# A change to a kernel

A Trainium2 kernel in Tile. Each change is traced through the code before it is run; then its result is given, and at the end why.

## The inputs

From the reference program:

~~~python
D_MODEL = 1024
BATCH = 1
SEQ = 512
DEPTH = 2
CHUNK = 64
N_MIXERS = 2
N_HEADS = 16
HEAD_DIM = D_MODEL // N_HEADS
IDX_HEADS = 8
IDX_DIM = 64
TOPK_MAX = 256
Q_BLOCK = 128
ROPE_THETA = 10000.0
SSM_GROUP = 16
N_GROUPS = D_MODEL // SSM_GROUP
SSM_STATE = 64
D_FF = 2816
CONV_W = 3
EPS = 1e-6
NEG = -1e30
N_ATTN = (DEPTH + 1) // 2
N_SSM = DEPTH // 2
IN_COLS = 3 * D_MODEL + IDX_HEADS * IDX_DIM + IDX_DIM + IDX_HEADS
kernel_name = "chunk_causal_dsa_s5_hybrid"
_drawn_inputs = setup_inputs
def setup_inputs(seed: int = 0) -> dict:
    key = jax.random.key(seed)
    ks = jax.random.split(key, 32)
    D = D_MODEL
    f32 = jnp.float32
    nrm = lambda k, shape, s: jax.random.normal(k, shape, f32) * s
    x = nrm(ks[0], (BATCH, SEQ, D), 1.0)
    c = nrm(ks[1], (BATCH, D), 1.0)
    offsets = jax.random.randint(ks[2], (BATCH, 1), 0, 4096, dtype=jnp.int32)
    positions = (offsets + jnp.arange(SEQ, dtype=jnp.int32)[None, :]).astype(jnp.int32)
    n_idx = jnp.arange(SSM_STATE, dtype=f32)
    return {
        "x": x,
        "c": c,
        "positions": positions,
        "ada_w": nrm(ks[3], (DEPTH, D, 6 * D), 0.5 * D ** -0.5),
        "ada_b": nrm(ks[4], (DEPTH, 6 * D), 0.02),
        "norm_mix": 1.0 + nrm(ks[5], (DEPTH, D), 0.02),
        "norm_ffn": 1.0 + nrm(ks[6], (DEPTH, D), 0.02),
        "attn_w_in": nrm(ks[7], (N_ATTN, D, IN_COLS), D ** -0.5),
        "attn_q_gain": 1.0 + nrm(ks[8], (N_ATTN, HEAD_DIM), 0.02),
        "attn_k_gain": 1.0 + nrm(ks[9], (N_ATTN, HEAD_DIM), 0.02),
        "attn_w_out": nrm(ks[10], (N_ATTN, D, D), D ** -0.5),
        "ssm_a_re": -0.5 * jnp.exp(nrm(ks[11], (N_SSM, N_GROUPS, SSM_STATE), 0.05)),
        "ssm_a_im": math.pi * n_idx + nrm(ks[12], (N_SSM, N_GROUPS, SSM_STATE), 0.05),
        "ssm_log_dt": jax.random.uniform(ks[13], (N_SSM, N_GROUPS), f32, math.log(1e-3), math.log(1e-1)),
        "ssm_b_re": nrm(ks[14], (N_SSM, N_GROUPS, SSM_STATE, SSM_GROUP), (2 * SSM_GROUP) ** -0.5),
        "ssm_b_im": nrm(ks[15], (N_SSM, N_GROUPS, SSM_STATE, SSM_GROUP), (2 * SSM_GROUP) ** -0.5),
        "ssm_c_re": nrm(ks[16], (N_SSM, N_GROUPS, SSM_GROUP, SSM_STATE), SSM_STATE ** -0.5),
        "ssm_c_im": nrm(ks[17], (N_SSM, N_GROUPS, SSM_GROUP, SSM_STATE), SSM_STATE ** -0.5),
        "ssm_d": nrm(ks[18], (N_SSM, D), 1.0),
        "ssm_w_glu": nrm(ks[19], (N_SSM, D, 2 * D), D ** -0.5),
        "ffn_w_up": nrm(ks[20], (DEPTH, D, 2 * D_FF), D ** -0.5),
        "ffn_conv_w": nrm(ks[21], (DEPTH, CONV_W, 2 * D_FF), CONV_W ** -0.5),
        "ffn_conv_b": nrm(ks[22], (DEPTH, 2 * D_FF), 0.02),
        "ffn_w_down": nrm(ks[23], (DEPTH, D_FF, D), D_FF ** -0.5),
    }
def setup_inputs(seed=0):
    import zlib
    import numpy as np
    out = dict(_drawn_inputs(seed))
    spreads = {}
    factors = {'norm_mix': 8.0,
     'norm_ffn': 6.197,
     'attn_q_gain': 8.0,
     'attn_k_gain': 8.0,
     'ssm_a_re': 64.0,
     'ssm_a_im': 36.752,
     'ssm_log_dt': 42.792,
     'ssm_b_re': 51.272,
     'ssm_b_im': 48.576,
     'ssm_c_re': 52.368,
     'ssm_c_im': 49.304,
     'ffn_conv_b': 6.877}
    for name, (base, spread) in spreads.items():
        noise = np.random.default_rng([zlib.crc32(name.encode()), seed]).standard_normal(out[name].shape)
        drawn = base * np.exp(spread * noise) if base else spread * noise
        out[name] = __import__('jax').numpy.asarray(drawn.astype(out[name].dtype))
    for name, factor in factors.items():
        out[name] = (out[name] * factor).astype(out[name].dtype)
    return out
~~~

## The kernel

This version passes the check below. Parts that the changes do not touch are left out, as marked.

~~~python
import math
from contextlib import ExitStack
import numpy as np
import concourse.bass as bass
import concourse.tile as tile
from concourse import mybir
from concourse._compat import with_exitstack
F32 = mybir.dt.float32
F32R = mybir.dt.float32r
BF = mybir.dt.bfloat16
I32 = mybir.dt.int32
AF = mybir.ActivationFunctionType
ALU = mybir.AluOpType
AX = mybir.AxisListType
PSUM = bass.MemoryType.PSUM
P = 128
# ... lines 17 to 39 left out
class Op:
    __slots__ = ("e", "m", "fn", "a", "k", "outs", "ins", "dma", "ready")
    def __init__(self, e, m, fn, a, k, dma):
# ... lines 43 to 47 left out
        if acc is not None:
            self.outs.append(acc)
# ... lines 50 to 72 left out
def took(op, alone=False):
    out, ins = op.outs[0], op.ins
    n = max(size(v) for v in (out, *ins[:1]))
    if op.e == "PE":
# ... lines 77 to 108 left out
    if op.e == "S":
# ... lines 110 to 130 left out
class Alt:
    def __init__(self, *ops):
        self.ops = ops
class Task:
    __slots__ = ("gen", "prio", "ops", "cond", "n", "ready", "name", "alts")
class Sched:
    def __init__(self):
        self.now = 0.0
        self.free = {e: 0.0 for e in ("PE", "V", "S", "G", "SP")}
# ... lines 140 to 148 left out
    def spawn(self, gen, prio):
        t = Task()
        self.n += 1
        t.gen, t.prio, t.ops, t.cond, t.n, t.ready, t.name, t.alts = gen, prio, None, None, self.n, 0.0, gen.__name__, ()
        self.tasks.append(t)
        self.advance(t)
    def region(self, ap):
# ... lines 156 to 174 left out
        if 1 < many <= 128:
            at = [lo]
            for s, c in dims:
                at = [a + s * i for a in at for i in range(c)]
            parts = tuple((a, a + run) for a in sorted(at))
        return ap.tensor.name, (p0, p0 + cnt, lo, hi, parts)
    def when(self, op):
        t = 0.0
        for aps, i in ((op.ins, 1), (op.outs, 2)):
            for ap in aps:
                name, g = self.region(ap)
                for h, v in self.rec.get(name, {}).items():
                    at = max(0.0 if op.e == v[2] == "PE" else v[0], v[1] if i == 2 else 0.0)
                    if at > t and self.meet(g, h):
                        t = at
# ... lines 190 to 211 left out
    def advance(self, t):
        while True:
# ... lines 214 to 219 left out
            if callable(r):
                if r():
                    continue
                t.cond, t.ops = r, None
                return
            t.alts = r.ops if isinstance(r, Alt) else ()
            t.ops = [t.alts[0]] if t.alts else [r] if isinstance(r, Op) else list(r)
            if not t.ops:
                continue
            t.cond = None
            t.ready = max([self.now] + [self.when(o) for o in t.ops])
# ... lines 231 to 235 left out
    def issue(self, t):
        for op in t.ops:
# ... lines 238 to 242 left out
            busy, lat = took(op, len(t.ops) == 1)
            if f == "S" and not op.dma and self.funcs is not None:
# ... lines 245 to 259 left out
            if op is t.ops[0]:
                self.now = max(self.now, start)
            self.done(op, end)
            self.log.append((start, end, f, op.m, op.outs[0].tensor.name, t.name))
            op.fn(*op.a, **op.k)
        t.ops = None
        self.advance(t)
    def behind(self, e, prio=5):
        return max(self.free[e], self.now) + sum(took(o)[0] for t in self.tasks if t.ops and t.ops[0].e == e
                                                 and t.ready < self.now + 1.5 and self.prio(t) < prio for o in t.ops)
    def prio(self, t):
        return t.prio() if callable(t.prio) else t.prio
    def run(self):
        while self.tasks:
# ... lines 274 to 283 left out
            for t in self.tasks:
                if t.ops:
                    per.setdefault(t.ops[0].e, []).append((max(t.ready, self.held(t.ops[0])), self.prio(t), t.n, t, None))
            for t in self.tasks:
                if t.ops:
                    for op in t.alts[1:]:
                        e, p = t.ops[0].e, (self.prio(t), t.n)
                        behind = max(self.free[e], t.ready, self.held(t.ops[0]))
                        for r, q, n, u, _ in per[e]:
                            if (q, n) < p and r < behind + 1.0:
                                behind += sum(took(o)[0] for o in u.ops)
                        if max(self.free[op.e], t.ready, self.held(op)) + took(op)[0] < behind + took(t.ops[0])[0]:
                            per.setdefault(op.e, []).append((max(t.ready, self.held(op)), *p, t, op))
            for e, ts in per.items():
                at = max(self.free[e], min(r for r, *_ in ts))
                if e == "G":
                    first = min((p for _, p, _, t, op in per.get("V", ()) if t.ready <= at and shares_port(op or t.ops[0])),
                                default=99)
                    ts = [c for c in ts if c[1] <= first or not shares_port(c[4] or c[3].ops[0])
                          or self.free["V"] >= at + took(c[4] or c[3].ops[0])[0]]
                    if not ts:
                        continue
                    at = max(self.free[e], min(r for r, *_ in ts))
                _, _, go, op = min((p, n, t, op) for r, p, n, t, op in ts if r <= at + 0.02)
                if best is None or at < best[0]:
                    best = (at, e, go, op)
# ... lines 310 to 314 left out
            at, e, go, op = best
            if op is not None:
                go.ops = [op]
            if e == "PE" and self.warm and at - self.free[e] > 1.6:
                self.warm(at)
            self.issue(go)
class Res:
# ... lines 322 to 327 left out
    def get(self, name, shape=None, dtype=F32):
# ... lines 329 to 331 left out
        at = self.slots.pop(0)
        ap = self.pool.tile(shape or [P, self.cols], dtype, tag=self.tag, bufs=self.n, name=name)
        self.s.rec[ap.tensor.name] = {(0, P, 0, 1 << 40, ()): [at, 0.0, ""]}
        return ap
    def put(self, *tiles):
        for ap in tiles:
            self.used -= 1
            assert self.used >= 0
            self.slots.append(self.s.last(ap.tensor.name))
@with_exitstack
def tile_kernel(ctx: ExitStack, tc, t, out):
    nc = tc.nc
    Z = Sched()
    V, S, G, PE, SP = (Engine(k, e) for k, e in (
        ("V", nc.vector), ("S", nc.scalar), ("G", nc.gpsimd), ("PE", nc.tensor), ("SP", nc.sync)))
    families = {AF.Silu: "silu", AF.Exp: "exp", AF.Gelu_apprx_tanh: "gelu", AF.Sigmoid: "sigmoid"}
# ... lines 348 to 351 left out
    rpool = ctx.enter_context(tc.tile_pool(name="rows", bufs=1))
# ... lines 353 to 359 left out
    bank = Res(Z, psum, "bank", 8, 512)
# ... lines 361 to 365 left out
    def need(banks=0, tmps=0, quads=0):
        return lambda: (state["side"] + banks <= state["side_max"] and bank.free() >= banks
                        and tmp.free() >= tmps and quad.free() >= quads)
    def sbank(name):
        state["side"] += 1
        return bank.get(name)
    def sput(*b):
        state["side"] -= len(b)
        bank.put(*b)
# ... lines 375 to 394 left out
    def DS(dst, src):
        return S.dma_start(dst, src)
    def DM(dst, src):
        return SP.dma_start(dst, src)
    class Stream:
# ... lines 400 to 414 left out
        def splits(self):
            while self.ns < len(self.plan):
# ... lines 417 to 423 left out
                yield S.copy(wh[:, :n], raw[:, :n])
# ... lines 425 to 444 left out
    def ffn_plan(layer):
        p = []
        for half in range(2):
            p += [(t["w_up"][layer, 2 * half * HT + m], 1024) for m in range(2 * HT)]
            for ch in range(2):
                for kk in range(6):
                    i = half * HT + 2 * kk
                    n2 = min(2, HT - 2 * kk)
                    p.append((t["w_down"][layer, ch, :, i:i + n2, :].rearrange("p k n -> p (k n)"), 512 * n2))
# ... lines 454 to 469 left out
        yield need(tmps=1)
# ... lines 471 to 473 left out
    def ada_end(layer, grp, acc, brow):
        yield need(tmps=1)
        rows = tmp.get("rows")
        yield V.tensor_add(rows, acc, brow)
        tmp.put(brow)
        sput(acc)
        yield need(banks=1)
        tr = sbank("adat")
        yield [PE.transpose(tr[:, j * P:(j + 1) * P], rows[:, j * P:(j + 1) * P], ident) for j in range(4)]
# ... lines 483 to 486 left out
        sput(tr)
# ... lines 488 to 493 left out
        if layer and not grp:
            yield DM(mod_d.rearrange("v h n -> (v h) n"), rows[::32, :])
        if grp:
            vec = 3 * grp - 1
            o = vec - 2 * grp
            yield DM(gate_d[layer, grp - 1], rows[64 * o:64 * o + 64:32, :])
        tmp.put(rows)
# ... lines 501 to 506 left out
    def ada_first():
# ... lines 508 to 522 left out
        yield need(tmps=1)
# ... lines 524 to 526 left out
        for c in range(4):
            yield need(banks=1)
            acc = sbank("ada")
            for kk in range(4):
                yield lambda: (c, kk) in raws
                w = raws.pop((c, kk))
                yield [PE.matmul(acc[32 * q:32 * q + 32, :P], cond_r[:, 2 * kk + k, :],
                                 w[:, k, q // 2, (q % 2) * P:(q % 2 + 1) * P], start=(kk + k == 0),
                                 stop=(kk + k == 4), tile_position=(0, 32 * q)) for k in range(2) for q in range(4)]
                quad.put(w)
            yield need(tmps=1)
            rows = tmp.get("rows")
            yield V.tensor_add(rows[:, :P], acc[:, :P], brow[:, c])
            sput(acc)
            yield need(banks=1)
            tr = sbank("adat")
            yield PE.transpose(tr[:, :P], rows[:, :P], ident)
            tmp.put(rows)
            cs = slice(2 * c, 2 * c + 2)
            yield V.tensor_copy(mods[:, 0, 0:2, cs], tr[:, :P].rearrange("p (v h r) -> p v h r", v=2, h=2)[:, :, :, 0])
            sput(tr)
# ... lines 548 to 554 left out
    def ada_sum(layer, grp, room, on_pe=0):
        yield need(quads=3 + room)
        part = [quad.get("part") for _ in range(2)] if on_pe < KT else None
        raws = []
        acc = None
        def loads():
            for k in range(KT):
                for v in range(2):
# ... lines 563 to 565 left out
                    raws.append(r)
        spawn(loads(), 9)
        if on_pe:
            yield need(banks=1)
            acc = sbank("ada")
        for k in range(KT):
            if k < on_pe:
                yield lambda: len(raws) == 2
                yield [PE.matmul(acc[32 * (2 * v + hf):32 * (2 * v + hf) + 32, :], cond_r[:, k, :],
                                 raws[v][:, hf * 512:(hf + 1) * 512], start=(k == 0), stop=(k == KT - 1),
                                 tile_position=(0, 32 * (2 * v + hf))) for v in range(2) for hf in range(2)]
# ... lines 577 to 579 left out
            for v in range(2):
# ... lines 581 to 587 left out
                else:
                    yield S.activation(w, w, AF.Copy, scale=cond[:, k:k + 1])
# ... lines 590 to 593 left out
        if on_pe < KT:
            if not on_pe:
                yield need(banks=1)
                acc = sbank("ada")
            yield [PE.matmul(acc[32 * (2 * v + hf):32 * (2 * v + hf) + 32, :], ones, part[v][:, hf * 512:(hf + 1) * 512],
                             start=not on_pe, stop=True, tile_position=(0, 32 * (2 * v + hf)))
# ... lines 600 to 602 left out
    def mm3(o, lh, ll, rh, rl, start, stop):
        return [PE.matmul(o, lh, rh, start=start, stop=False),
                PE.matmul(o, lh, rl, start=False, stop=False),
                PE.matmul(o, ll, rh, start=False, stop=stop)]
    def gemm(nk, n, lh, ll, post, tail=4, ready=None, bready=None, mark=None, cols=None, mid=None):
# ... lines 608 to 631 left out
        tiles = []
        for b in blocks:
            if bready:
                yield lambda: bready(b)
            for k in range(main, nk):
                if ready:
                    yield lambda: ready(k)
                if (k - main) // 2 >= len(tiles):
                    tiles.append((yield from WS.get()))
# ... lines 641 to 644 left out
    def warm(at):
# ... lines 646 to 648 left out
        Z.free["PE"] = max(Z.free["PE"], Z.last(sm_a.tensor.name))
        step = 0.224 if Z.free["PE"] > 15 else 0.28
        while Z.free["PE"] + 0.5 < at:
            nc.tensor.matmul(ps[:, :P], ident, ident, start=True, stop=True)
            Z.free["PE"] += step
# ... lines 654 to 657 left out
        yield V.tensor_scalar(v, ss, scale, add, op0=ALU.mult, op1=ALU.add)
# ... lines 659 to 661 left out
    def squares(b, lo, hi):
        yield need(tmps=1)
        jk = tmp.get("jk", [P, 1024], BF)
        ss = small.tile([P, 1], F32, tag="ss", bufs=8, name="ss")
        yield S.activation(jk[:, :hi - lo], x[:, b, lo:hi], AF.Square, accum_out=ss)
# ... lines 667 to 677 left out
        yield need(quads=1)
# ... lines 679 to 681 left out
    def norm_block(b, ni, sh, H, key):
        xn = yield from norm_rows(b)
        for hf in range(2):
            yield need(banks=1, tmps=1)
            pt = sbank("nt")
            ht = tmp.get("ht", [P, 4, P])
            yield [PE.transpose(pt[:, j * P:(j + 1) * P], xn[:, (4 * hf + j) * P:(4 * hf + j + 1) * P], ident)
                   for j in range(4)]
            bs = slice(b * P, (b + 1) * P)
            for j in range(4):
                k = 4 * hf + j
                yield S.activation(ht[:, j], pt[:, j * P:(j + 1) * P], AF.Identity, scale=acol[:, ni, k:k + 1],
                                   bias=sh[:, k:k + 1])
            sput(pt)
            ks = slice(4 * hf, 4 * hf + 4)
            yield V.tensor_copy(H[:, ks, 0, bs], ht)
            yield V.tensor_sub(H[:, ks, 1, bs], ht, H[:, ks, 0, bs])
# ... lines 699 to 702 left out
    def norm_first(b, xT):
        xn = yield from norm_rows(b)
        for hf in range(2):
            yield need(banks=1)
            pt = sbank("nt")
            yield [PE.transpose(pt[:, j * P:(j + 1) * P], xn[:, (4 * hf + j) * P:(4 * hf + j + 1) * P], ident)
                   for j in range(4)]
            for i in range(2):
                dst = xT[2 * hf + i][:, :, b * P:(b + 1) * P]
                src = pt[:, 256 * i:256 * i + 256].rearrange("p (k n) -> p k n", k=2)
                yield Alt(S.copy(dst, src), V.tensor_copy(dst, src))
            sput(pt)
        quad.put(xn)
        flags.add(("xT", b))
    def mod_first(xT, H):
        for c in range(4):
            yield has(("ada0", c), *[("xT", b) for b in range(NB)])
            for i in range(2):
                k = 2 * c + i
                yield S.activation(H[:, k, 0], xT[c][:, i], AF.Identity, scale=acol[:, 0, k:k + 1],
# ... lines 723 to 730 left out
    def sincos(pool, ang, shape, tag):
        k = pool.tile(shape, F32, tag=tag + "k", bufs=1, name="sck")
        yield V.tensor_scalar(k, ang, 1.0 / TWO_PI, MAGIC, op0=ALU.mult, op1=ALU.add)
        yield V.tensor_scalar(k, k, MAGIC, None, op0=ALU.subtract)
# ... lines 735 to 740 left out
        yield S.activation(s, r, AF.Sin)
        c = pool.tile(shape, F32, tag=tag + "c", bufs=1, name="scc")
        yield S.activation(k, r, AF.Sin, scale=0.5)
# ... lines 744 to 760 left out
    def consts():
# ... lines 762 to 764 left out
        yield S.activation(cond, ccol, AF.Silu)
# ... lines 766 to 769 left out
    def tables():
# ... lines 771 to 777 left out
        for hf in range(2):
            sl = slice(hf * 32, hf * 32 + 32)
# ... lines 780 to 787 left out
    def idx_post(ci):
        def post(b, ps):
            hs = slice(4 if b == 0 else 0, 5) if ci == 0 else slice(0, 4)
# ... lines 791 to 804 left out
            if ci == 0:
                yield S.copy(m[:, 5], m[:, 4])
            yield need(banks=1)
            pt = sbank("it")
            js = range(2) if ci else range(3) if b else range(2, 3)
            yield [PE.transpose(pt[:, j * P:(j + 1) * P], m[:, 2 * j:2 * j + 2].rearrange("p h d -> p (h d)"), ident)
                   for j in js]
            tmp.put(m)
            bs = slice(b * P, (b + 1) * P)
            if b > 0:
                yield S.copy(IX["q"][ci][:, :, bs], pt[:, :256].rearrange("p (j q) -> p j q", j=2))
            if ci == 0:
                yield V.tensor_copy(IX["k"][:, bs], pt[:, 2 * P:3 * P])
            sput(pt)
            flags.add(("idx", ci, b))
        return post
    def idx_gemm(hh, hl):
# ... lines 822 to 824 left out
        for kk in range(4):
            w = []
            for ci in range(2):
                w.append((yield from WS.get()))
# ... lines 829 to 843 left out
    def topk():
        yield has(*[("idx", ci, b) for ci in range(2) for b in range(NB) if b or not ci])
        for b in range(1, NB):
# ... lines 847 to 849 left out
            for h0 in range(0, 8, 2):
                yield need(banks=2, tmps=2)
                pl = [sbank("pl") for _ in range(2)]
                rl = [tmp.get("relu") for _ in range(2)]
                qt = IX["q"][h0 // 4]
                rows = [slice(64 * e, 64 * e + 64) for e in range(2)]
                yield [PE.matmul(pl[e][:, :Wd], qt[rows[e], (h0 % 4) // 2, b * P:(b + 1) * P], IX["k"][rows[e], :Wd],
                                 start=True, stop=True) for e in range(2)]
                for e in range(2):
                    h = h0 + e
                    yield S.activation(rl[e][:, :Wd], pl[e][:, :Wd], AF.Relu, scale=0.125)
                    sput(pl[e])
# ... lines 862 to 868 left out
            for _ in range(16):
# ... lines 870 to 881 left out
    def kq_post(q):
        def post(b, ps):
# ... lines 884 to 894 left out
            for h in range(8):
                yield S.activation(sq[:, h], v[:, h], AF.Square, accum_out=ss[:, h:h + 1])
# ... lines 897 to 904 left out
            yield need(banks=1)
            pt = sbank("kt")
            yield [PE.transpose(pt[:, j * P:(j + 1) * P], m[:, 2 * j:2 * j + 2].rearrange("p h d -> p (h d)"), ident)
                   for j in range(4)]
            tmp.put(m)
            for i in range(2):
                yield S.copy(KQ[q][i][:, :, b * P:(b + 1) * P],
                             pt[:, 256 * i:256 * i + 256].rearrange("p (j q) -> p j q", j=2))
            sput(pt)
            flags.add(("kq", q, b))
        return post
    def v_post(q2):
        def post(b, ps):
            yield S.copy(VT[q2][b // 2][:, b % 2], ps)
# ... lines 919 to 921 left out
    def unit(q, b, j):
        Wd = (b + 1) * P
        bs = slice(b * P, (b + 1) * P)
# ... lines 925 to 929 left out
        yield need(banks=2, tmps=4)
        state["units"] += 1
        ps = [sbank("S") for _ in range(2)]
        s = [tmp.get("s") for _ in range(2)]
        pT = [tmp.get("pT") for _ in range(2)]
        yield [PE.matmul(ps[e][:, :Wd], qT[64 * e:64 * e + 64, j, bs], kT[64 * e:64 * e + 64, j, :Wd],
# ... lines 936 to 939 left out
        sput(*ps)
        for e in range(2):
            yield S.activation(s[e][:, :Wd], s[e][:, :Wd], AF.Exp, scale=-1.0, bias=nb_[:, e:e + 1],
# ... lines 943 to 946 left out
        for e in range(2):
            yield need(banks=1)
            pt = sbank("pt")
            yield [PE.transpose(pt[:, kb * P:(kb + 1) * P], s[e][:, kb * P:(kb + 1) * P], ident) for kb in range(b + 1)]
            tmp.put(s[e])
            yield Alt(S.copy(pT[e][:, :Wd], pt[:, :Wd]), V.tensor_copy(pT[e][:, :Wd], pt[:, :Wd]))
            sput(pt)
        yield need(banks=1)
        po = sbank("po")
        yield [PE.matmul(po[64 * e:64 * e + 64, :P],
                         VT[q // 2][kb // 2][:, kb % 2, ((h0 + e) % 8) * 64:((h0 + e) % 8 + 1) * 64],
                         pT[e][:, kb * P:(kb + 1) * P], start=(kb == 0), stop=(kb == b), tile_position=(0, 64 * e))
               for kb in range(b + 1) for e in range(2)]
        tmp.put(*pT)
        o = OT[h0 // 2]
        yield S.copy(o[:, 0, bs], po[:, :P])
        yield V.tensor_sub(o[:, 1, bs], po[:, :P], o[:, 0, bs])
        sput(po)
# ... lines 965 to 1017 left out
    def ffn(layer, Hs, then, last, hready, mid=None):
# ... lines 1019 to 1021 left out
        def up_post(m, ps):
# ... lines 1023 to 1025 left out
            yield S.activation(cv, ps, AF.Identity, scale=w[:, 2:3], bias=cb[:, layer, m:m + 1])
# ... lines 1027 to 1032 left out
            yield S.activation(cv, cv, AF.Silu)
# ... lines 1034 to 1038 left out
            yield S.copy(a[:, 0], cv)
# ... lines 1040 to 1042 left out
        def up(m, group, parts):
# ... lines 1044 to 1046 left out
            for pt in range(parts):
                for g in range(group):
                    yield lambda: hready((pt + 1) * n)
                    if pt == 0:
                        ws_.append((yield from WS.get()))
# ... lines 1052 to 1057 left out
                    for k in range(KT):
                        ws = slice(k * P, (k + 1) * P)
                        h0, h1 = Hs[:, k, 0, pt * n:(pt + 1) * n], Hs[:, k, 1, pt * n:(pt + 1) * n]
                        yield [PE.matmul(o, wh[:, ws], h0, start=(k == 0), stop=False),
                               PE.matmul(o, wh[:, ws], h1, start=False, stop=False),
                               PE.matmul(o, wl[:, ws], h0, start=False, stop=(k == KT - 1))]
# ... lines 1064 to 1101 left out
    class Carve:
        def __init__(self, whole):
            self.whole, self.at, self.tags = whole, 0, {}
        def tile(self, shape, dtype, tag=None, bufs=1, name=None):
            n = math.prod(shape[1:])
            tag = tag or name
            if tag not in self.tags:
                self.tags[tag] = self.at
                self.at += 128 if tag.startswith("cm") else n
# ... lines 1111 to 1113 left out
    def constants(kp, ap):
        S2 = [P, 32]
        yield has(("mask", 2))
        yield need(quads=2)
# ... lines 1118 to 1124 left out
        yield S.activation(dt, ldt, AF.Exp)
# ... lines 1126 to 1130 left out
        yield S.activation(dec, la, AF.Exp)
# ... lines 1132 to 1180 left out
        for i in range(5):
            ep.append((yield from square(ep[-1], f"f{i}", kp)))
# ... lines 1183 to 1194 left out
    def store_ops(qt, jq, p1, C, ks, dB):
        for g2 in range(2):
            r32 = slice(64 * g2, 64 * g2 + 32)
            yield V.tensor_add(ks[r32, jq, 0:16], ks[r32, jq, 0:16], dB[r32, jq])
        for h in range(2):
            yield DM(P1_d[qt, :, jq.start + 2 * h:jq.start + 2 * h + 2], p1[h])
        for i in range(2):
            yield DM(C_d[qt, i, :, jq], C[i][:, :, 1:].rearrange("p j k c -> p j (k c)"))
        quad.put(*C)
        tmp.put(*p1)
        flags.add(("stored", qt, jq.start))
        if jq.start:
            yield has(("stored", qt, 0))
            for s in range(8):
                for g2 in range(2):
                    yield DM(K_d[qt][16 * s:16 * s + 16, 8 * g2:8 * g2 + 8, 16 * s:],
                             ks[64 * g2:64 * g2 + 16, :, :P - 16 * s])
            quad.put(ks)
# ... lines 1213 to 1215 left out
        yield need(quads=2)
# ... lines 1217 to 1222 left out
    def build_tables(bp):
        ep, d8 = BC["ep"], BC["d8"]
        for qt in range(4):
            js = slice(8 * qt, 8 * qt + 8)
            yield need(tmps=5)
            T = [tmp.get(f"T{i}", [P, 8, 64]) for i in range(3)]
            yield V.tensor_copy(T[2], d8[:, js, None].to_broadcast([P, 8, 64]))
# ... lines 1230 to 1232 left out
            for i in range(6):
                n = 1 << i
                yield from cmul(bp, [T[q][:, :, n:2 * n] for q in range(2)], [T[q][:, :, 0:n] for q in range(2)],
                                [ep[i][q][:, js, None].to_broadcast([P, 8, n]) for q in range(2)], [P, 8, n], G, "ctab")
            yield from store_tables(qt, T)
    def build_ops(bp):
        coef, pw, pr = BC["coef"], BC["pw"], BC["pr"]
        for qt in range(4):
            js = slice(8 * qt, 8 * qt + 8)
            b_in = bp.tile([P, 2, 8, 16], F32, tag="b_in", bufs=1, name="b_in")
            yield DS(b_in, t["ssm_b"][:, :, js])
            dB = bp.tile([P, 8, 16], F32, tag="dB", bufs=2, name="dB")
            for g2 in range(2):
                yield DS(dB[64 * g2:64 * g2 + 32], t["ssm_d"][g2:g2 + 1, js].to_broadcast([32, 8, 16]))
            c_in = bp.tile([P, 2, 8, 16], F32, tag="c_in", bufs=1, name="c_in")
            yield DS(c_in, t["ssm_c"][:, :, js])
            for g2 in range(2):
                r32 = slice(64 * g2, 64 * g2 + 32)
                yield V.tensor_mul(dB[r32], dB[r32], dm[r32, None, :].to_broadcast([32, 8, 16]))
            bb = bp.tile([P, 2, 9, 16], F32, tag="bb", bufs=1, name="bb")
            bt = bp.tile([P, 2, 8, 16], F32, tag="bt", bufs=1, name="bt")
            ct = bp.tile([P, 2, 8, 16], F32, tag="ct", bufs=1, name="ct")
            yield V.memset(bb[:, :, 8], 0.0)
            yield from cmul(bp, [bb[:, i, :8] for i in range(2)],
                            [coef[i][:, js, None].to_broadcast([P, 8, 16]) for i in range(2)],
                            [b_in[:, i] for i in range(2)], [P, 8, 16], V)
            yield V.tensor_scalar(c_in[:, 1], c_in[:, 1], -1.0, None, op0=ALU.mult)
            yield V.tensor_copy(ct[:, 0], c_in[:, 1])
            yield V.tensor_scalar(ct[:, 1], c_in[:, 0], -1.0, None, op0=ALU.mult)
            yield V.tensor_scalar(bt[:, 0], bb[:, 1, :8], -1.0, None, op0=ALU.mult)
            yield V.tensor_copy(bt[:, 1], bb[:, 0, :8])
            yield need(quads=4)
            ks = quad.get("ks", [P, 8, P])
            for hq in range(2):
                yield need(quads=5, tmps=5)
                p1 = [tmp.get("p1", [P, 2, 2, P]) for _ in range(2)]
                Wt = [tmp.get("W", [P, 2, 2, 8, 16]) for _ in range(2)]
                C = [quad.get(f"C{i}", [P, 4, 9, 16]) for i in range(2)]
                for ii in range(4):
                    jj = 4 * hq + ii
                    j = 8 * qt + jj
                    yield need(tmps=1)
                    u = tmp.get("u", [P, 2, 2, 8, 16])
                    for i, m in enumerate((bb, bt)):
                        yield Alt(*[E.tensor_mul(u[:, i], pr[i][:, j, None, :, None].to_broadcast([P, 2, 8, 16]),
                                                 m[:, :, jj, None, :].to_broadcast([P, 2, 8, 16])) for E in (V, G)])
                    yield Alt(*[E.tensor_add(Wt[ii // 2][:, :, ii % 2], u[:, 0], u[:, 1]) for E in (G, V)])
                    tmp.put(u)
                    yield need(tmps=2)
                    u = [tmp.get(f"u{i}", [P, 2, 9, 16]) for i in range(2)]
                    for i, m in enumerate((c_in, ct)):
                        yield Alt(*[E.tensor_mul(u[i], pw[i][:, None, :, j, None].to_broadcast([P, 2, 9, 16]),
                                                 m[:, :, jj, None, :].to_broadcast([P, 2, 9, 16])) for E in (V, G)])
                    for i in range(2):
                        yield Alt(*[E.tensor_add(C[i][:, ii], u[0][:, i], u[1][:, i]) for E in (G, V)])
                    tmp.put(*u)
                for h in range(2):
                    yield need(banks=1)
                    pt = sbank("wt")
                    yield [PE.transpose(pt[:, (2 * a + i) * P:(2 * a + i + 1) * P],
                                        Wt[h][:, i, a].rearrange("p s c -> p (s c)"), ident)
                           for a in range(2) for i in range(2)]
# ... lines 1295 to 1323 stand in the diff
            yield from ada_sum(1, grp, 2 if grp else 5, ADA_PE[1])
    def ada_scale():
        yield need(tmps=1)
        brow = tmp.get("brow")
        yield DS(brow, t["ada_scale"])
        raws = []
        def loads():
            for k in range(KT):
                yield need(quads=3)
                r = quad.get("raw")
                yield DM(r, ada_src(1, 2, k, 0))
                raws.append(r)
        spawn(loads(), 9)
        yield need(banks=1)
        acc = sbank("ada")
        for kk in range(4):
            yield lambda: len(raws) >= 2
            ws = [raws.pop(0) for _ in range(2)]
            yield [PE.matmul(acc[32 * (2 * v + hf):32 * (2 * v + hf) + 32, :], cond_r[:, 2 * kk + v, :],
                             ws[v][:, hf * 512:(hf + 1) * 512], start=(kk == 0), stop=(kk == 3),
                             tile_position=(0, 32 * (2 * v + hf))) for v in range(2) for hf in range(2)]
            quad.put(*ws)
        yield need(tmps=1)
        rows = tmp.get("rows")
        yield V.tensor_add(rows, acc, brow)
        tmp.put(brow)
        sput(acc)
        yield need(banks=1)
        tr = sbank("adat")
        yield [PE.transpose(tr[:, j * P:(j + 1) * P], rows[:, j * P:(j + 1) * P], ident) for j in range(4)]
        tmp.put(rows)
        m = mods[:, 1, 4, :].rearrange("p (c j) -> p c j", c=2)
        parts = tr.rearrange("p (j v c r) -> p v c j r", j=4, v=2, c=2)
        yield V.tensor_copy(m, parts[:, 0, :, :, 0])
        yield V.tensor_add(m, m, parts[:, 1, :, :, 0])
        sput(tr)
        yield V.scalar_tensor_tensor(acol[:, 3, :], mods[:, 1, 4, :], 1.0, gains[:, 3, :], op0=ALU.add, op1=ALU.mult)
        flags.add(("ada", 1, 2))
    def ada_gate():
        yield has(("up", 1, 0))
        yield need(quads=4)
        part = quad.get("part")
        raws = []
        def loads():
            for k in range(KT):
# ... lines 1369 to 1371 left out
                raws.append(r)
# ... lines 1373 to 1382 left out
        yield need(banks=1, tmps=1)
        acc = sbank("ada")
        yield [PE.matmul(acc[64 + 32 * hf:96 + 32 * hf, :], ones, part[:, hf * 512:(hf + 1) * 512], start=True, stop=True,
                         tile_position=(0, 64 + 32 * hf)) for hf in range(2)]
        quad.put(part)
        rows = tmp.get("rows")
        yield V.tensor_add(rows[64:], acc[64:], brow[64:])
        tmp.put(brow)
        sput(acc)
        yield DM(gate_d[1, 1], rows[64::32, :])
        tmp.put(rows)
        yield need(quads=2)
# ... lines 1395 to 1400 left out
        yield need(quads=5)
# ... lines 1402 to 1406 left out
        yield V.scalar_tensor_tensor(a, a, 1.0, gr, op0=ALU.add, op1=ALU.mult)
# ... lines 1408 to 1412 left out
        yield need(tmps=1)
# ... lines 1414 to 1418 left out
        yield need(tmps=1)
# ... lines 1420 to 1427 left out
    OPS = {}
# ... lines 1429 to 1431 left out
    U = []
    HG = {}
    SP_ = {}
    def new_x8():
        xu = rpool.tile([P, 2, 4096], F32, tag="R", bufs=1, name="XU")
        X8.append(xu[:, 0].rearrange("p (s f) -> p s f", s=8))
# ... lines 1438 to 1443 left out
    def load_ops():
        for q in range(4):
# ... lines 1446 to 1449 left out
            p1 = [quad.get("p1", [P, 4, 2, P]) for _ in range(2)]
# ... lines 1451 to 1457 left out
            if q == 1:
                yield need(quads=5)
                r = [quad.get("op", [P, 8, P]) for _ in range(4)]
# ... lines 1461 to 1466 left out
            Kt, CA = r[:2], r[2:]
            for i in range(2):
                yield DM(Kt[i], K_d[q][:, 8 * i:8 * i + 8])
            for i in range(2):
                yield DM(CA[i], C_d[q, i])
            OPS[q] = p1, CA, Kt, q == 1
    def grouped():
        return X8[0].rearrange("c s (k g) -> c (s k) g", g=32)
    def u_four(m):
        yield need(banks=1)
        pu = sbank("pu")
        yield [PE.transpose(pu[:, 96 * i:96 * i + 96], grouped()[:96, :, 4 * m + i], ident[:96, :96]) for i in range(4)]
        src = pu[:, :384].rearrange("p (g b h c) -> p h g b c", g=4, b=3, h=2)
        for h in range(2):
            dst = U[2 * h + m // 4][:, 4 * (m % 4):4 * (m % 4) + 4, :48].rearrange("p g (b c) -> p g b c", b=3)
            yield Alt(S.copy(dst, src[:, h]), V.tensor_copy(dst, src[:, h]))
        sput(pu)
        flags.add(("u", m))
    def u_last(i):
        yield need(banks=1)
        pu = sbank("pv")
        yield [PE.transpose(pu[:, 32 * g:32 * g + 32], grouped()[96:, :, 16 * i + g], ident[96:, 96:]) for g in range(16)]
        src = pu.rearrange("p (g h c) -> p h g c", g=16, h=2)
        for h in range(2):
            dst = U[2 * h + i][:, :, 48:]
            yield Alt(*[o for o in ((S.copy(dst, src[:, h]), V.tensor_copy(dst, src[:, h])) if h == i else
                                    (V.tensor_copy(dst, src[:, h]), S.copy(dst, src[:, h])))])
        sput(pu)
        flags.add(("ul", i))
    def u_all():
        yield has(*[("xd", b) for b in range(3)])
        yield need(quads=4)
        U.extend(quad.get("U", [P, 16, 64]) for _ in range(4))
# ... lines 1500 to 1504 left out
    def ssm_quarter(q):
        yield lambda: q in OPS and q in TT and (q == 0 or ("s", q - 1) in flags)
        p1, CA, Kt, own = OPS[q]
        T, tres = TT[q]
        parts = [slice(0, 8)] if q else [slice(0, 4), slice(4, 8)]
        def addsub(t_add, o, a, b):
            return Alt(*[(E.tensor_add if t_add else E.tensor_sub)(o, a, b) for E in ((G, V) if q else (V, G))])
        def states(n, js):
            return [PE.matmul(St[n][i][64 * g2:64 * g2 + 64, jj * 64:jj * 64 + 64],
                              p1[jj // 4][:, jj % 4, i, 64 * g2:64 * g2 + 64], U[q][:, 2 * jj + g2],
                              start=True, stop=True, tile_position=(0, 64 * g2))
                    for jj in range(js.start, js.stop) for i in range(2) for g2 in range(2)]
        def turn(s_, js):
            c = slice(64 * js.start, 64 * js.stop)
            yield V.tensor_mul(tt[0][:, c], s_[0][:, c], T[0][:, c])
            yield V.tensor_mul(tt[1][:, c], s_[1][:, c], T[1][:, c])
            yield addsub(True, tt[0][:, c], tt[0][:, c], tt[1][:, c])
            yield V.tensor_mul(tt[2][:, c], s_[1][:, c], T[0][:, c])
            yield V.tensor_mul(tt[3][:, c], s_[0][:, c], T[1][:, c])
            yield addsub(False, tt[2][:, c], tt[2][:, c], tt[3][:, c])
        def turn_back(s_, js):
            c = slice(64 * js.start, 64 * js.stop)
            def sh(a):
                return a.rearrange("p (j c) -> p j c", j=8)[:, js, :63]
            for i in range(2):
                yield V.tensor_tensor_scan(s_[i][:, c], T[2][:, c], tt[2 * i][:, c], 0.0, op0=ALU.mult, op1=ALU.add)
            yield V.tensor_mul(tt[0][:, c], s_[0][:, c], T[0][:, c])
            yield V.tensor_mul(tt[1][:, c], s_[1][:, c], T[1][:, c])
            yield addsub(False, X[0][:, js, 1:], sh(tt[0]), sh(tt[1]))
            yield V.tensor_mul(tt[2][:, c], s_[1][:, c], T[0][:, c])
            yield V.tensor_mul(tt[3][:, c], s_[0][:, c], T[1][:, c])
            yield addsub(True, X[1][:, js, 1:], sh(tt[2]), sh(tt[3]))
        yield need(banks=2 * len(parts))
        res = yield from pick(6)
        St = [[sbank("sre") for _ in range(2)] for _ in parts]
        tt = [res.get(f"t{i}") for i in range(4)]
        X = [res.get(f"X{i}", [P, 8, 64]) for i in range(2)]
        for i in range(2):
            yield G.memset(X[i][:, :, 0], 0.0)
        yield has(*[("u", 4 * (q % 2) + m) for m in range(4)], ("ul", q % 2))
        for n, js in enumerate(parts):
            yield states(n, js)
        quad.put(*p1)
        flags.add(("s", q))
        yield lambda: quad.free() >= 1
        gy = quad.get("gy", [P, 8, 8, 16])
        spawn(ssm_out(q, X, CA, Kt, own, gy, res), 1.05 + 0.1 * q)
        for n, js in enumerate(parts):
            yield from turn(St[n], js)
            yield from turn_back(St[n], js)
            sput(*St[n])
            for h in range(2):
                if js.start <= 4 * h < js.stop:
                    flags.add(("x", q, h))
        res.put(*tt)
        tres.put(*T)
# ... lines 1561 to 1582 stand in the diff
            quad.put(*Kt, *CA)
        res.put(*X)
        yield lambda: quad.free() >= 2
        Hq = [quad.get("H", [P, 2, L], F32R) for _ in range(2)]
        for th_ in range(2):
            yield need(banks=1)
            pg = sbank("pg")
            yield [PE.transpose(pg[:, tt_ * P:(tt_ + 1) * P], gy[:, 4 * th_ + tt_].rearrange("p j c -> p (j c)"), ident)
                   for tt_ in range(4)]
            for g2 in range(2):
                src = pg.rearrange("p (t g c) -> p t g c", t=4, g=2)[:, :, g2]
                dh = Hq[g2][:, 0].rearrange("p (c t) -> p t c", t=8)[:, 4 * th_:4 * th_ + 4]
                dl = Hq[g2][:, 1].rearrange("p (c t) -> p t c", t=8)[:, 4 * th_:4 * th_ + 4]
                yield S.copy(dh, src)
                yield V.tensor_sub(dl, src, dh)
            sput(pg)
        quad.put(gy)
        HG[q] = Hq
        flags.add(("g", q))
    sg = {}
    def b_post(b, ps):
        yield need(tmps=1)
        sg[b] = tmp.get("sg")
        yield S.activation(sg[b], ps, AF.Sigmoid)
        bank.put(ps)
    def a_post(ch, then):
        def post(b, ps):
            yield lambda: b in sg and (1, 2) in gates
            s_ = sg.pop(b)
            yield V.tensor_mul(s_, ps, s_)
            bank.put(ps)
            yield G.tensor_mul(s_, s_, gates[1, 2][:, ch * 512:(ch + 1) * 512])
            xs = x[:, b, ch * 512:(ch + 1) * 512]
            yield V.tensor_add(xs, xs, s_)
            tmp.put(s_)
            if ch:
                yield from then(b)
            else:
                yield from first_half(b)
        return post
    def main():
        yield has("consts")
        H = new_H()
        hh, hl = hf(H)
        xT = [quad.get("xT", [P, 2, L]) for _ in range(4)]
# ... lines 1628 to 1642 left out
        for kind, q in (("kq", 0), ("kq", 1), ("v", 0), ("kq", 2), ("kq", 3), ("v", 1)):
# ... lines 1644 to 1647 left out
            else:
                yield lambda: quad.free() >= 4
                VT[q] = [quad.get("vt", [P, 2, 512]) for _ in range(2)]
# ... lines 1651 to 1655 left out
        yield from gemm(KT, 512, oh[0], oh[1], resid(0, 2, 0, None, True), tail=4,
                        bready=lambda b: all(("o", k, b) in flags for k in range(KT)))
# ... lines 1658 to 1661 left out
        yield from gemm(KT, 512, oh[0], oh[1], resid(0, 2, 1, to_ffn(0, HF)), tail=8)
# ... lines 1663 to 1666 left out
        bp = bctx.enter_context(tc.tile_pool(name="build", bufs=1))
# ... lines 1668 to 1701 left out
        tiles = []
        for b0 in (0, 2):
            acc = {}
            for k in range(KT):
                yield lambda: ("g", k // 2) in flags
                if k // 2 == len(tiles):
                    tiles.append((yield from WS.get()))
# ... lines 1709 to 1719 left out
        yield from gemm(KT, 512, gh[0], gh[1], a_post(0, None), tail=4)
        yield from gemm(KT, 512, gh[0], gh[1], b_post, tail=4)
        H1 = new_H()
        yield from gemm(KT, 512, gh[0], gh[1], a_post(1, to_ffn(1, H1)), tail=8)
# ... lines 1724 to 1740 left out
    if SCHED_LOG is not None:
        SCHED_LOG.append(Z)
SCHED_LOG = None
def layout(inp):
    c = np.ascontiguousarray
    f = lambda n: np.asarray(inp[n])
    r = {}
    def fp(a, axis=-1):
        a = np.moveaxis(a, axis, -1)
        s = a.shape
        a = np.swapaxes(a.reshape(s[:-1] + (-1, 32, 16)), -1, -2).reshape(s)
        return np.moveaxis(a, -1, axis)
    r["x"] = fp(f("x")[0])
    r["c"] = f("c").reshape(8, 128).T
    r["positions"] = f("positions").reshape(4, 128).T
    r["ada_w"] = fp(f("ada_w"))
    r["ada_b"] = fp(f("ada_b"))
    r["norm_gain"] = fp(np.stack([f("norm_mix"), f("norm_ffn")], 1)).reshape(4, 8, 128).transpose(2, 0, 1)
    r["qk_gain"] = np.stack([f("attn_q_gain")[0], f("attn_k_gain")[0]])[None]
    w = fp(f("attn_w_in")[0], 0).reshape(4, 2, 128, -1)
    s3, s4 = 3072, 3584
    def pairs(cols):
        return c(cols.transpose(0, 2, 1, 3)).reshape(4, 128, -1)
    r["w_idx0"] = pairs(np.concatenate([w[..., s3:s3 + 256], w[..., s4:s4 + 64]], -1))
    r["w_idx1"] = pairs(np.concatenate([w[..., s3 + 256:s4], w[..., s4 + 64:]], -1))
    o = []
    for q2 in range(2):
        for q in (2 * q2, 2 * q2 + 1):
            o.append(pairs(np.concatenate([w[..., 1024 + 256 * q:1280 + 256 * q], w[..., 256 * q:256 * q + 256]], -1)))
        o.append(pairs(w[..., 2048 + 512 * q2:2560 + 512 * q2]))
    r["w_qkv"] = np.stack(o)
    r["w_out"] = fp(f("attn_w_out")[0]).reshape(4, 2, 128, 2, 512).transpose(3, 0, 2, 1, 4).reshape(2, 4, 128, 1024)
    up = fp(f("ffn_w_up"), 1).reshape(2, 8, 128, 2, 22, 128)
    r["w_up"] = up.transpose(0, 4, 3, 2, 1, 5).reshape(2, 44, 128, 1024)
    r["conv_w"] = f("ffn_conv_w").reshape(2, 3, 2, 22, 128).transpose(4, 0, 3, 2, 1).reshape(128, 2, 44, 3)
    r["conv_b"] = f("ffn_conv_b").reshape(2, 2, 22, 128).transpose(3, 0, 2, 1).reshape(128, 2, 44)
    r["w_down"] = fp(f("ffn_w_down")).reshape(2, 22, 128, 2, 512).transpose(0, 3, 2, 1, 4)
    def gp(a):
        a = a.reshape((32, 2, 64) + a.shape[2:])
        return np.moveaxis(a, 0, 2).reshape((128, 32) + a.shape[3:])
    ldt = np.broadcast_to(f("ssm_log_dt")[0][:, None], (64, 64))
    r["ssm_a"] = np.stack([gp(f("ssm_a_re")[0]), gp(f("ssm_a_im")[0]), gp(ldt)], 1)
    r["ssm_b"] = np.stack([gp(f("ssm_b_re")[0]), gp(f("ssm_b_im")[0])], 1)
    r["ssm_c"] = np.stack([gp(f("ssm_c_re")[0].transpose(0, 2, 1)), gp(f("ssm_c_im")[0].transpose(0, 2, 1))], 1)
# ... lines 1785 to 1791 stand in the diff
    r["inv_freq"] = (10000.0 ** (-np.arange(32) / 32)).astype(np.float32)[None]
    wide = lambda n: np.broadcast_to(r.pop(n).reshape(1, -1), (128, r_size[n]))
    r_size = {n: r[n].size for n in ("inv_freq", "qk_gain")}
    flat = lambda n: c(r.pop(n)).reshape(128, -1)
    pos = c(r.pop("positions")).astype(np.int32).view(np.float32)
    r["small_a"] = np.concatenate([flat("c"), flat("norm_gain"), pos, wide("inv_freq"), wide("qk_gain"), flat("ident")], 1)
    r["small_b"] = np.concatenate([flat("ssm_a"), flat("ssm_dmask"), flat("conv_w"), flat("conv_b")], 1)
    r["ada_w0"] = r["ada_w"][0, :, :2048].reshape(4, 2, 128, 2, 4, 256).transpose(4, 0, 2, 1, 3, 5).reshape(4, 4, 128, 1024)
    r["gain_row"] = np.broadcast_to(fp(f("norm_mix")[1])[None], (128, 1024))
    b = r.pop("ada_b")
    r["ada_rows"] = np.repeat(b.reshape(2, 3, 4, 512), 32, axis=2)
    r["ada_scale"] = np.concatenate([r["ada_rows"][1, 2, :64], np.zeros((64, 512), np.float32)])
    r["ada_first"] = np.repeat(b[0, :2048].reshape(2, 4, 2, 128).transpose(0, 2, 1, 3).reshape(4, 4, 128), 32, axis=0)
    return {k: c(v) for k, v in r.items()}
def unlayout(o):
    return np.ascontiguousarray(np.swapaxes(o.reshape(o.shape[:-1] + (2, 16, 32)), -1, -2).reshape(o.shape))
def kernel(**inputs):
    import concourse.bacc as bacc
    from concourse.bass_utils import run_bass_kernel_spmd
    nc = bacc.Bacc("TRN2", target_bir_lowering=False, num_devices=1)
    arrays, t = {}, {}
    for name, a in layout(inputs).items():
        arrays[f"in_{name}_dram"] = a
        t[name] = nc.dram_tensor(f"in_{name}_dram", a.shape, mybir.dt.from_np(a.dtype), kind="ExternalInput").ap()
    out = nc.dram_tensor("out_0_dram", (1, L, D), F32, kind="ExternalOutput").ap()
    with tile.TileContext(nc) as tc:
        tile_kernel(tc, t, out)
    r = run_bass_kernel_spmd(nc, [arrays], core_ids=[0])
    return unlayout(r.results[0]["out_0_dram"])
~~~

## The check

Each version is built for the chip and then run in the instruction-level simulator with its race detector on. The run must end, and the outputs must be finite and agree with the reference within bounds. A version can fail by a data race, a semaphore race, a deadlock, NaN or inf, wrong values, a read of memory that it has not written, or a refusal by the build. The simulator fills memory that was never written with NaN and refuses most reads of bytes that still belong to an earlier tile. Tile gives a tile its slot at its first write; tiles of one tag take their slots in the order in which the code first writes them, while other ready work may be reordered; a deadlock over slots is found when the kernel is built.

## Change 1, to the kernel above

~~~diff
--- before.py
+++ after.py
@@ -1295,29 +1295,18 @@
                     tmp.put(Wt[h])
                     yield S.copy(p1[h].rearrange("p j i m -> p (j i m)"), pt)
                     sput(pt)
-                yield need(banks=1)
-                kb = sbank("kb")
-                ops = []
-                for ih in range(2):
-                    for i in range(2):
-                        for g2 in range(2):
-                            rows = slice(64 * g2, 64 * g2 + 64)
-                            for ip in range(2):
-                                ii = 2 * ih + ip
-                                jj = 4 * hq + ii
-                                qd = 64 * g2 + 32 * ip
-                                ops.append(PE.matmul(kb[qd:qd + 32, ih * P:(ih + 1) * P],
-                                                     bb[:, i].rearrange("p j c -> p (j c)")[rows, 16 * jj:16 * jj + 32],
-                                                     C[i][rows, ii, 0:8].rearrange("p k c -> p (k c)"),
-                                                     start=(i == 0), stop=(i == 1), tile_position=(64 * g2, qd)))
-                yield ops
+                yield need(banks=2)
+                kb = [sbank("kb") for _ in range(2)]
+                yield [PE.matmul(kb[g2][32 * ii:32 * ii + 32, :P],
+                                 bb[:, i].rearrange("p j c -> p (j c)")[64 * g2:64 * g2 + 64, 16 * (4 * hq + ii):16 * (4 * hq + ii) + 32],
+                                 C[i][64 * g2:64 * g2 + 64, ii, 0:8].rearrange("p k c -> p (k c)"),
+                                 start=(i == 0), stop=(i == 1), tile_position=(64 * g2, 32 * ii))
+                       for i in range(2) for ii in range(4) for g2 in range(2)]
                 jq = slice(4 * hq, 4 * hq + 4)
                 for g2 in range(2):
-                    for ip in range(2):
-                        qd = 64 * g2 + 32 * ip
-                        yield S.copy(ks[64 * g2:64 * g2 + 32, jq.start + ip:jq.stop:2],
-                                     kb[qd:qd + 32, :2 * P].rearrange("p (a b) -> p a b", a=2))
-                sput(kb)
+                    for ii in range(4):
+                        yield S.copy(ks[64 * g2:64 * g2 + 32, jq.start + ii], kb[g2][32 * ii:32 * ii + 32, :P])
+                sput(*kb)
                 spawn(store_ops(qt, jq, p1, C, ks, dB), 5.5)
     def ada1(*groups):
         for grp in groups:
@@ -1561,22 +1550,21 @@
     def ssm_out(q, X, CA, Kt, own, gy, res):
         for h in range(2):
             yield has(("x", q, h))
-            yield need(banks=1)
-            py = sbank("py")
+            yield need(banks=2)
+            py = [sbank("py") for _ in range(2)]
             js = range(4 * h, 4 * h + 4)
-            o = lambda j, g2: py[64 * g2:64 * g2 + 64, (j % 4) * P:(j % 4 + 1) * P]
-            ops = [PE.matmul(o(j, g2), U[q][:, 2 * j + g2], Kt[g2][:, j], start=(j == js[0]), stop=False,
-                             tile_position=(0, 64 * g2)) for j in js for g2 in range(2)]
-            for i in range(2):
-                for j in js:
-                    for g2 in range(2):
-                        r = slice(64 * g2, 64 * g2 + 64)
-                        ops.append(PE.matmul(o(j, g2), X[i][r, j], CA[i][r, j], start=False, stop=(i == 1 and j == js[-1]),
-                                             tile_position=(64 * g2, 64 * g2)))
-            yield ops
-            yield S.activation(gy[:, :, 4 * h:4 * h + 4].rearrange("p t j c -> p j t c"),
-                               py.rearrange("p (j t c) -> p j t c", j=4, t=8), AF.Gelu_apprx_tanh)
-            sput(py)
+            at = lambda j: 64 * (j % 2)
+            o = lambda j, g2: py[g2][at(j):at(j) + 64, j % 4 // 2 * P:(j % 4 // 2 + 1) * P]
+            yield [PE.matmul(o(j, g2), U[q][:, 2 * j + g2], Kt[g2][:, j], start=(j < js[2]), stop=False,
+                             tile_position=(0, at(j))) for g2 in range(2) for j in js]
+            r = [slice(64 * g2, 64 * g2 + 64) for g2 in range(2)]
+            yield [PE.matmul(o(j, g2), X[i][r[g2], j], CA[i][r[g2], j], start=False, stop=(i == 1 and j >= js[2]),
+                             tile_position=(64 * g2, at(j))) for i in range(2) for j in js for g2 in range(2)]
+            for g2 in range(2):
+                js_ = slice(4 * h + 2 * g2, 4 * h + 2 * g2 + 2)
+                yield S.activation(gy[:, :, js_].rearrange("p t j c -> p j t c"),
+                                   py[g2][:, :256].rearrange("p (j t c) -> p j t c", j=2, t=8), AF.Gelu_apprx_tanh)
+            sput(*py)
         flags.add(("y", q))
         quad.put(U[q])
         if own:
@@ -1785,7 +1773,8 @@
     r["ssm_d"] = f("ssm_d").reshape(32, 2, 16).transpose(1, 0, 2)
     p = np.arange(128)
     r["ssm_dmask"] = ((p % 32)[:, None] == np.arange(16)).astype(np.float32)
-    wg = fp(f("ssm_w_glu")[0]).reshape(4, 8, 2, 16, 2, 2, 512).transpose(0, 2, 1, 3, 4, 5, 6).reshape(4, 2, 128, 2, 2, 512)
+    wg = fp(f("ssm_w_glu")[0]).reshape(4, 2, 2, 2, 2, 16, 2, 2, 512).transpose(0, 3, 1, 4, 2, 5, 6, 7, 8)
+    wg = wg.reshape(4, 2, 128, 2, 2, 512)
     wg = wg.transpose(4, 3, 0, 2, 1, 5)[:, ::-1]
     r["w_glu"] = wg.reshape(4, 4, 128, 1024)
     r["ident"] = np.eye(128, dtype=np.float32)
~~~

### Trace

1. Hunks in order.
- Hunk 1 (`build_ops`): one side bank `kb` becomes a list of two, one per `g2`. Matmul destinations, `tile_position` and list order change; four copies into `ks` become eight narrower ones; `sput(*kb)`.
- Hunk 2 (`ssm_out`): one `py` becomes two. The partition half is now chosen by `j % 2`, the bank by `g2`; `start`, `stop` and `tile_position` change; one Gelu becomes two, writing `gy` at other group positions.
- Hunk 3 (`layout`): the `w_glu` rows get another permutation.

2. Hunk 1, indices.
- With hq=0, ii=0, g2=0: destination `kb[0][0:32, :128]`, stationary `bb[0:64, i, cols 0:32]`, moving `C[i][0:64, 0, 0:8]` = 8*16 = 128 columns, tile (0, 0).
- Middle, ii=2, g2=1: `kb[1][64:96]`, columns 32:64 of rows 64:128, tile (64, 64).
- Last, hq=1, ii=3, g2=1: jj=7, columns 112:144. `bb` is [P, 2, 9, 16], so 144 columns exist, and slot 8 is zeroed by `V.memset(bb[:, :, 8], 0.0)`. This is in bounds and written.
- The row of each tile position equals the operands' start partition (64*g2), and the column equals the output's start (32*ii), as the Trainium skill on the tensor engine requires.

3. Does any `start` in hunk 1 clear another open group? Order is i, then ii, then g2: eight starts (i=0), then eight accumulations (i=1). Each (g2, ii) owns bank `kb[g2]`, quadrant ii. The PSUM page of the Trainium skill says that a first matmul clears the whole bank on the quadrants it writes. No two groups share bank and quadrant, so i=1 adds to its own i=0.

4. Do two row tiles meet in one bank? Neighbours in the list are (row 0, col 32*ii) and (row 64, col 32*ii), in the same column group and the same partitions. Their banks are `kb[0]` and `kb[1]`, and row tile 0 never writes `kb[1]`. The same page warns of different row tiles in one bank and quadrant; the split by g2 removes that case.

5. Copies. Old: `ks[64*g2:64*g2+32, jq.start + ip::2]` put ih=a at j = jq.start+ip+2a, which is jq.start+ii. New: `ks[64 * g2:64 * g2 + 32, jq.start + ii]` from `kb[g2][32*ii:32*ii+32, :P]`. For g2=1, ii=3, hq=1: partitions 96:128 to `ks[64:96, 7]`. Shapes are [32, 128] on both sides. ScalarE may read PSUM, and starts are quadrant boundaries; moving 32 partitions between quadrants already occurs in the replaced code (96 to 64). The Trainium skill states no ban on it. Rows 16:32 hold the neighbouring group as before, and `store_ops` stores only `ks[64 * g2:64 * g2 + 16`. The bytes that matter are equal.

6. Hunk 2, destinations. For h=0, js = 0..3; `at` = 0, 64, 0, 64; column block `j % 4 // 2` = 0, 0, 1, 1.
- py[g2]: j=0 at [0:64, 0:128], j=1 at [64:128, 0:128], j=2 at [0:64, 128:256], j=3 at [64:128, 128:256].
- h=1, js = 4..7: j % 4 repeats the same pattern.
- All of `[:, :256]` is written, which is exactly what the activation reads. No unwritten columns are read.

7. Bits in hunk 2. First list, g2=0: j=0 start clears quadrants 0-1 of py[0]; j=1 start clears quadrants 2-3, leaving j=0's bits; j=2, without start, finds columns 128:256 clear in quadrants 0-1 and overwrites; j=3 likewise in 2-3. `j < js[2]` is true for exactly the first two. The same holds for py[1]. The second list has start=False everywhere, so both i add on set bits. Could the second list run ahead of the first? It is a later yield on the same engine, and that skill states that matmuls complete in program order.
 Stop lands on js[2] and js[3] at i=1, one per partition half, the last writes of each half. The engine ignores that flag anyway according to the PSUM page.

8. Row tiles in hunk 2. First list: 128-row stationary `U[q][:, 2j+g2]`, 64 columns, position (0, at(j)), output at at(j). Second: rows 64*g2, position (64*g2, at(j)). Row tile 0 writes only py[0], row tile 64 only py[1]. Neighbours (j=0, g2=0) and (j=0, g2=1) hit the same partitions but different banks; (j=1, g2=0) is another column tile of row tile 0. No two 64-row tiles of different rows share a bank. The 128-row matmul before them uses both row halves of the array, so it cannot run beside a 64-row one as a separate row tile in its column group. The last one, j=3 into py[1], occupies columns 64:128, and the next 64-row writer of py[1] is (64, 0), in quadrants 0-1, which are others.

9. Contraction data: `U[q][:, 2j+g2]` with `Kt[g2][:, j]`, and `X[i][r[g2], j]` with `CA[i][r[g2], j]`, are the old pairs unchanged. `has(("x", q, h))` still precedes them.

10. Does the moved order reach the GLU consistently? Write j = 4h + 2m + e. The result for (j, g2, chunk) now sits at partition 64e+chunk, group position 4h + 2*g2 + m, since `js_` starts at 4h+2*g2 and the source column block is m. The view `p t j c -> p j t c` gives [P, 2, 8, 16], matching the source. After the transposes, `(t g c)` splits columns by partition half, so `Hq[e]` holds feature (h, g2, m, c) at row 64h+32*g2+16m+c.
 Hunk 3: `reshape(4, 2, 2, 2, 2, 16, 2, 2, 512)` names axes q, h, m, e, g2, c, then the three column axes. Old `(4, 8, 2, 16)` was q, j, g2, c, and 8 splits as h, m, e with weights 4, 2, 1. `transpose(0, 3, 1, 4, 2, 5, ...)` yields q, e, (h, g2, m, c). That is exactly `Hq[e]` and its row. Spot value: q=0, j=6, g2=1: h=1, m=1, e=0, so position 4+2+1=7 in `Hq[0]`; the weight row is 64+32+16 = 112 of half 0, which is 7*16. They agree. The later transpose and reshape are untouched with the same six dimensions. The printed consumers index by k; lines 1709 to 1719 are left out.

11. Bank counts. `need(banks=2)` takes both banks together, so no task holds one while waiting for the other. Holders of `kb` and `py` wait for no further bank before `sput`. `side_max` and its settings are left out; `ssm_quarter` asks for 4 when q=0 and 2 later, so two can be met in the SSM phase. Could St holders starve `ssm_out`? They pass `quad.free() >= 1` after `quad.put(*p1)` returned two tiles, then run turns that need no bank and release. For `build_ops` the limit in that phase is not printed; nothing printed makes two impossible out of eight.
 First writes follow the get order: kb[0], kb[1] and py[0], py[1], so slots of the tag come in order.

12. Weighing. Indices, bits, row tiles and the weight permutation all close. The riskiest new access is the regrouped `gy`, closed by `transpose(0, 3, 1, 4, 2, 5, 6, 7, 8)`. What remains is a small risk of a deadlock from the unseen `side_max`. The forecast is a pass.

Verdict before the run: it passes the check (chance of passing: 88 in 100).

### Result

The version passed the check.

## Why change 1 passed

A near version failed with a data race:

~~~text
PsumBankConflict: PSUM bank conflict (core 0): PE WRITE(py_8330) and the earlier PE WRITE(py_8330) both use PSUM bank 3, partitions 64-95, and nothing orders them: the earlier instruction is PE instruction #3805 and engine PE is only synchronized with PE instructions through #3759. PSUM collision: two Tensor Engine matmuls from different row tiles (stationary operands at SBUF partitions 64 and 0, tiling mode 64x64) write the same PSUM bank quadrant (partitions 64-127 and 64-127) without ordering. The PE array runs different row tiles of one tiling mode concurrently; on trn2 this is NRT error 1004 (PSUM_COLLISION) at 4 or more fp32 columns per matmul and silently wrong sums at 1-2 columns.
[cut]
~~~

From that version to this one (the hunks that bear on the fault; one other is left out):

~~~diff
--- before.py
+++ after.py
@@ -1551,21 +1551,19 @@
         for h in range(2):
             yield has(("x", q, h))
-            yield need(banks=1)
-            py = sbank("py")
+            yield need(banks=2)
+            py = [sbank("py") for _ in range(2)]
             js = range(4 * h, 4 * h + 4)
-            at = lambda j, g2: 64 * ((j + g2) % 2)
-            o = lambda j, g2: py[at(j, g2):at(j, g2) + 64, (j % 4) * P:(j % 4 + 1) * P]
-            ops = [PE.matmul(o(j, g2), U[q][:, 2 * j + g2], Kt[g2][:, j], start=(j == js[0]), stop=False,
-                             tile_position=(0, at(j, g2))) for j in js for g2 in range(2)]
-            for i in range(2):
-                for j in js:
-                    for g2 in range(2):
-                        r = slice(64 * g2, 64 * g2 + 64)
-                        ops.append(PE.matmul(o(j, g2), X[i][r, j], CA[i][r, j], start=False, stop=(i == 1 and j == js[-1]),
-                                             tile_position=(64 * g2, at(j, g2))))
-            yield ops
-            yield S.activation(gy[:, :, 4 * h:4 * h + 4].rearrange("p t j c -> p j t c"),
-                               py.rearrange("p (j t c) -> p j t c", j=4, t=8), AF.Gelu_apprx_tanh)
-            sput(py)
+            at = lambda j: 64 * (j % 2)
+            o = lambda j, g2: py[g2][at(j):at(j) + 64, j % 4 // 2 * P:(j % 4 // 2 + 1) * P]
+            yield [PE.matmul(o(j, g2), U[q][:, 2 * j + g2], Kt[g2][:, j], start=(j < js[2]), stop=False,
+                             tile_position=(0, at(j))) for g2 in range(2) for j in js]
+            r = [slice(64 * g2, 64 * g2 + 64) for g2 in range(2)]
+            yield [PE.matmul(o(j, g2), X[i][r[g2], j], CA[i][r[g2], j], start=False, stop=(i == 1 and j >= js[2]),
+                             tile_position=(64 * g2, at(j))) for i in range(2) for j in js for g2 in range(2)]
+            for g2 in range(2):
+                js_ = slice(4 * h + 2 * g2, 4 * h + 2 * g2 + 2)
+                yield S.activation(gy[:, :, js_].rearrange("p t j c -> p j t c"),
+                                   py[g2][:, :256].rearrange("p (j t c) -> p j t c", j=2, t=8), AF.Gelu_apprx_tanh)
+            sput(*py)
         flags.add(("y", q))
         quad.put(U[q])
~~~

The place most easily broken is PSUM sharing between row tiles in `ssm_out`. The state matmuls take their stationary operand from `X[i][r[g2], j]`, so g2 fixes row tile 0 or 64. The PSUM skill page says different row tiles may not access one bank at the same time and leaves the ordering to software.

In the passing version `py[g2][at(j):at(j) + 64, ...]` gives each row tile its own bank, so j may choose the partition half freely.

The near version kept one `py` and used `at = lambda j, g2: 64 * ((j + g2) % 2)`. There (j=0, g2=1) is row tile 64 writing partitions 64-127, and the next entry, (j=1, g2=0), is row tile 0 writing the same 64-127 of the same bank. The message names that: stationary operands at partitions 64 and 0, mode 64x64, both on 64-127, unordered. The pair of instructions is likely one of these neighbours; the message does not give j.

The replaced kernel also had one `py`, but `py[64 * g2:64 * g2 + 64, ...]` tied the half to g2, so the row tiles wrote different quadrants.

The new order also holds in value: `transpose(0, 3, 1, 4, 2, 5, 6, 7, 8)` matches `js_`.

The trace in hindsight. Steps 4 and 8 decided it: row tiles are split by bank through g2. Steps 6, 7 and 10 recount correctly, including weight row 112 for j=6, g2=1.

Step 8's statement that a 128-row matmul "cannot run beside a 64-row one" in its column group is a guess: the page quoted for row tiles does not say it in those words. The passing run reported no conflict there, which settles the checker's view and not the chip's.

Step 11 rested on the left-out `side_max`; the pass settles that two banks could be had in the simulator's build. Step 10 rested on the left-out consumer in lines 1709 to 1719; the agreeing outputs settle it.

To carry over. When a change moves matmul outputs between partition halves, list for each PSUM bank and quadrant which stationary start partitions write it, and in which tiling mode; two row tiles of one tiling mode there need separate banks or quadrants, or an ordering, and any new feature order must be matched in the weight layout.
